# A change to a kernel

A Trainium2 kernel in raw Bass. Each change is traced through the code before it is run; then its result is given, and at the end why.

## The inputs

From the reference program:

~~~python
D_MODEL = 1024
BATCH = 1
SEQ = 256
DEPTH = 2
HEAD_DIM = 64
N_HEADS_A = 4
N_HEADS_B = 4
N_HEADS_C = 4
N_HEADS_D = 4
N_KV_D = 2
DIFF_DIM = HEAD_DIM // 2
IDX_HEADS = 8
IDX_DIM = 64
TOPK_MAX = 256
WINDOW = 128
BLOCK = 128
D_FF = 4 * D_MODEL
D_PLE = 256
ROPE_THETA = 10000.0
EPS = 1e-6
NEG_INF = -1e30
MIX_WIDTH = (N_HEADS_A + N_HEADS_B + N_HEADS_C + N_HEADS_D) * HEAD_DIM
SPLIT_WIDTHS = (
    N_HEADS_A * HEAD_DIM, N_HEADS_A * HEAD_DIM, N_HEADS_A * HEAD_DIM,
    IDX_HEADS * IDX_DIM, IDX_DIM, IDX_HEADS,
    N_HEADS_B * HEAD_DIM, N_HEADS_B * HEAD_DIM, N_HEADS_B * HEAD_DIM,
    N_HEADS_B,
    N_HEADS_C * HEAD_DIM, N_HEADS_C * HEAD_DIM, N_HEADS_C * HEAD_DIM,
    N_HEADS_D * HEAD_DIM, N_KV_D * HEAD_DIM, N_KV_D * HEAD_DIM,
)
D_IN = sum(SPLIT_WIDTHS)
ATTN_GROUPS = ((128, 1), (512, 4), (2048, 16))
N_GROUPS = len(ATTN_GROUPS)
HEADS_PER_GROUP = 6
N_ATTN_HEADS = N_GROUPS * HEADS_PER_GROUP
ATTN_WIDTH = N_ATTN_HEADS * HEAD_DIM
def setup_inputs(seed=0):
    out = dict(first_inputs(seed))
    for name, value in second_inputs(seed + 1).items():
        if name != "x":
            out[name + "_2"] = value
    return out
def setup_inputs(seed=0):
    import zlib
    import numpy as np
    out = dict(_drawn_inputs(seed))
    spreads = {}
    factors = {'lambda_q2': 5.467,
     'diff_subln': 2.851,
     'norm_pre_mlp': 2.765,
     'norm_post_mlp': 2.983,
     'rel_bias_2': 8.0,
     'b_in_2': 8.0,
     'sinks': 4.735}
    for name, (base, spread) in spreads.items():
        noise = np.random.default_rng([zlib.crc32(name.encode()), seed]).standard_normal(out[name].shape)
        drawn = base * np.exp(spread * noise) if base else spread * noise
        out[name] = __import__('jax').numpy.asarray(drawn.astype(out[name].dtype))
    for name, factor in factors.items():
        out[name] = (out[name] * factor).astype(out[name].dtype)
    return out
~~~

## The kernel

This version passes the check below. Parts that the changes do not touch are left out, as marked.

~~~python
import math
from contextlib import ExitStack
import numpy as np
import concourse.bass as bass
from concourse import mybir
F32 = mybir.dt.float32
F32R = mybir.dt.float32r
BF16 = mybir.dt.bfloat16
I32 = mybir.dt.int32
ALU = mybir.AluOpType
ACT = mybir.ActivationFunctionType
AX = mybir.AxisListType
P = 128
DM = 1024
S = 256
TILES = S // P
DEPTH = 2
KB = DM // P
COLS = 512
UK = 4
UNIT = UK * COLS
RAW = 4
PARTS = 2
HD = 64
EPS = 1e-6
LN_EPS = 1e-5
NEG = -1e30
# ... lines 28 to 30 left out
A_Q, A_K, A_V, A_IQ, A_IK, A_IW = 0, 256, 512, 768, 1280, 1344
B_Q, B_K, B_V, B_F = 1352, 1608, 1864, 2120
C_Q, C_K, C_V = 2124, 2380, 2636
D_Q, D_K, D_V = 2892, 3148, 3276
D_IN = 3404
# ... lines 36 to 41 left out
ATTN_W = 1152
HG = 6
GROUPS = ((128, 1), (512, 4), (2048, 16))
RQ0 = 3 * ATTN_W
SEG1 = 7
LAST2 = RQ0 - 6 * COLS
IN2 = 11648
RH, RDV = 4, 512
YA_W = 384
# ... lines 51 to 53 left out
V_RET, V_GATE, V_AP, V_RP, V_OUT, V_FFN, UNITS2 = 14, 30, 46, 48, 56, 60, 104
T_QK, T_JOB, T_MIX, T_N2, T_P, T_MLP, T_PX, TS1 = 4, 11, 30, 34, 38, 40, 56, 60
T2_QK, T2_JOB, T2_YA, T2_RET, T2_YB, T2_M, T2_FX, T2_FFN, TS2 = 4, 13, 31, 34, 42, 50, 54, 58, 80
# ... lines 57 to 70 stand in the diff
    if t <= T2_QK:
        return t
    return t - (T2_YA - T2_QK) - (0 if t <= T2_RET else T2_YB - T2_RET)
class Tally:
    def __init__(self, sem, per, credit=0, step=1):
        self.sem, self.per, self.credit, self.step = sem, per, credit, step
    def at(self, blk, layer, k):
        base = self.credit + (DEPTH * self.per[0] if blk else 0)
        return layer * (self.per[blk] * self.step) + (k + base) * self.step
def constants():
    i = np.arange(P)
    c = {}
    ident = np.eye(P, dtype=np.float32)
    tri = (np.arange(S)[:, None] <= np.arange(S)[None, :]).astype(np.float32)
# ... lines 85 to 91 stand in the diff
                             np.where(i[None] > i[:, None], 0.0, NEG)], 1).astype(np.float32)
# ... lines 93 to 100 left out
    c["c_rot"] = np.ascontiguousarray(np.stack([tile_rows(np.cos(ang)), tile_rows(np.sin(ang))], 1)).astype(np.float32)
# ... lines 102 to 109 left out
    ok = np.concatenate([np.tile((dist >= 0) & (d <= w) & (d % s == 0), (HG, 1)) for w, s in GROUPS])
    c["c_onehot"] = onehot
    c["c_ok"] = np.stack([ok.astype(np.float32), np.where(ok, 0.0, NEG).astype(np.float32)], 1)
    lam0 = np.array([0.8 - 0.6 * math.exp(-0.3 * n) for n in range(DEPTH)])
# ... lines 114 to 120 stand in the diff
        def psum(name, shape):
            return ctx.enter_context(nc.psum_tensor(name, shape, F32))
        def sem(name):
            return ctx.enter_context(nc.semaphore(name))
# ... lines 125 to 128 left out
        XH = sb("XH", [P, KB, S], F32R)
        XL = sb("XL", [P, KB, S], F32R)
        MH = sb("MH", [P, UK, S], F32R)
        ML = sb("ML", [P, UK, S], F32R)
        YH = sb("YH", [P, KB, S], F32R)
        YL = sb("YL", [P, KB, S], F32R)
        gains = sb("gains", [P, 2, DM])
        arena = sb("arena", [P, 17100])
        def room(lo, *dims):
            n = int(np.prod(dims))
            ap = arena[:, lo:lo + n]
            if len(dims) == 1:
                return ap
            names = "abcd"[:len(dims)]
            kw = {names[i]: dims[i] for i in range(1, len(dims))}
            return ap.rearrange(f"p ({' '.join(names)}) -> p {' '.join(names)}", **kw)
        Z = room(0, TILES, D_IN)
        DUP = room(6808, TILES, 384)
        QT = room(7576, 21, S)
        PR = room(12952, 2, 4, S)
        PT = room(15000, 2, TILES, 512)
# ... lines 150 to 156 left out
        TMP = room(2048, TILES, COLS)
# ... lines 158 to 173 stand in the diff
        TMP2 = room(12288, TILES, COLS)
        H2 = room(0, TILES, 256)
        swap = sb("swap", [P, 2, COLS])
        BIN = swap[:]
# ... lines 178 to 188 stand in the diff
        freq = sb("freq", [P, 96])
# ... lines 190 to 199 left out
        mx, nm, ls = (sb(n, [P, 12, 4]) for n in ("mx", "nm", "ls"))
        rl, es, ds_ = (sb(n, [P, 12, 4]) for n in ("rl", "es", "ds_"))
# ... lines 202 to 207 left out
        G = psum("G", [P, 4, 512])
        T = psum("T", [P, 2, 512])
        A = psum("A", [P, 2, 512])
# ... lines 211 to 214 left out
        s_used = Tally(sem("s_used"), (UNITS1, UNITS2), credit=PARTS)
        s_half = Tally(sem("s_half"), (2, 2))
        s_evac = Tally(sem("s_evac"), (CH1, 29), credit=2)
        s_t = Tally(sem("s_t"), (TS1, TS2))
        s_thi = Tally(sem("s_thi"), (TS1 - 26, TS2 - 35))
        s_tfree = Tally(sem("s_tfree"), (TS1, TS2), credit=2)
        s_x = Tally(sem("s_x"), (3, 2), credit=1)
# ... lines 222 to 237 left out
        s_log = Tally(sem("s_log"), (len(JOBS1), len(JOBS2)))
        s_nm = Tally(sem("s_nm"), (len(JOBS1), len(JOBS2)))
        s_exp = Tally(sem("s_exp"), (len(JOBS1), len(JOBS2)), credit=2)
        s_pv = Tally(sem("s_pv"), (len(JOBS1), len(JOBS2)))
        s_o = Tally(sem("s_o"), (len(JOBS1), len(JOBS2)), credit=2)
# ... lines 243 to 245 left out
        s_gain = Tally(sem("s_gain"), (2, 4), step=16)
        s_p = Tally(sem("s_p"), (1, 0), step=16)
        s_pp = Tally(sem("s_pp"), (2, 0), credit=2)
# ... lines 249 to 255 stand in the diff
        s_ro = Tally(sem("s_ro"), (0, RH))
# ... lines 257 to 263 left out
        s_const3 = sem("s_const3")
# ... lines 265 to 268 left out
        s_sin = sem("s_sin")
# ... lines 270 to 279 stand in the diff
                sp.wait_ge(s_lo.sem, s_lo.at(blk, L, u - RAW + 1))
                dst = raw[:, slot, 0:kb * cols].rearrange("p (k n) -> p k n", n=cols)
                return sp.dma_start(dst, src).then_inc(s_raw[slot].sem, 16)
# ... lines 283 to 285 left out
            def const(dst, src, sem_=s_const):
                sp.dma_start(dst, src).then_inc(sem_, 16)
# ... lines 288 to 335 left out
            with sp.Fori(0, DEPTH) as L:
# ... lines 337 to 349 left out
                    w_in_chunks(i, 0, 0, 0)
# ... lines 351 to 376 stand in the diff
# ... lines 377 to 419 left out
        def size(blk, c):
# ... lines 421 to 424 left out
            if c in (V_AP, V_AP + 1):
# ... lines 426 to 434 stand in the diff
# ... lines 435 to 445 left out
        def pair(n):
            return A[:, :, :] if n == 2 else G[:, 2 * n:2 * n + 2, :]
        @block.tensor
        def _(pe):
# ... lines 450 to 467 left out
            def bank_pair(n, cols=COLS):
                return lambda m: pair(n)[:, m, 0:cols]
            def chunk(blk, L, i, c, group, cols=COLS, hx=XH, lx=XL):
                for k in range(2):
                    unit(blk, L, i, c + k, hx, lx, UK * k, UK, cols, bank_pair(group, cols), k == 0, k == 1)
            def transposes(blk, L, i, t, blocks):
                pe.wait_ge(s_tfree.sem, s_tfree.at(blk, L, 2 * i + t - 1))
                for n, src in enumerate(blocks):
                    tr = nc.tensor.transpose(T[:, t % 2, n * P:(n + 1) * P], src, ident[:])
                tr.then_inc(s_t.sem, 1)
            def both(src, blocks):
                return [src[:, m, b * P:(b + 1) * P] for b in blocks for m in range(TILES)]
            def first_chunk(blk, L, c, t, xh, x, group=0):
                for k, (ready, n) in enumerate(((s_xh, xh), (s_x, x))):
                    pe.wait_ge(ready.sem, ready.at(blk, L, n))
                    turn(blk, L, 0, t + 2 * k, X[:, :, k * COLS:(k + 1) * COLS], UK)
                for k in range(2):
                    pe.wait_ge(s_tfree.sem, s_tfree.at(blk, L, t + 2 + 2 * k))
                    unit(blk, L, 0, c + k, XH, XL, UK * k, UK, COLS, bank_pair(group), k == 0, k == 1)
            def second_chunk(blk, L, c, between):
                unit(blk, L, 0, c, XH, XL, 0, UK, COLS, bank_pair(0), True, False)
                between()
                unit(blk, L, 0, c + 1, XH, XL, UK, UK, COLS, bank_pair(0), False, True)
            def turn(blk, L, i, t, src, nblocks, per=2):
                for b in range(0, nblocks, per):
                    transposes(blk, L, i, t + b // per, both(src, range(b, min(b + per, nblocks))))
            def job_outputs(blk, L, q, jobs, t0):
                kind, m, x = jobs[q]
                pe.wait_ge(s_tfree.sem, s_tfree.at(blk, L, t0 + job_end(jobs, q)))
# ... lines 497 to 521 stand in the diff
            pe.wait_ge(s_xin, 64)
            pe.wait_ge(s_bvec, 1)
            def logits1(L, q):
                kind, m, x = JOBS1[q]
# ... lines 526 to 529 left out
                if kind in "CD":
# ... lines 531 to 537 stand in the diff
                    dst = logit(q, u)
                    if kind == "C":
                        qb, kb = 13 + u // 2, 15 + u // 2
                        part = slice(32 * (2 * x + u % 2), 32 * (2 * x + u % 2) + 32)
# ... lines 542 to 555 left out
# ... lines 556 to 574 stand in the diff
                    if beside:
                        beside(q, False)
                    if q < len(jobs):
                        logits(L, q)
                    if beside:
                        beside(q, True)
                    if 1 <= q <= len(jobs):
                        job_turn(blk, L, q - 1, jobs, t0, probs)
                    if q >= 2:
                        job_outputs(blk, L, q - 2, jobs, t0)
# ... lines 585 to 680 left out
            with pe.Fori(0, DEPTH) as L:
                def w_in_chunk(i, c, u):
                    pe.wait_ge(s_evac.sem, s_evac.at(1, L, 2 * i + c - 1))
                    chunk(1, L, i, u, c % 2)
                first_chunk(1, L, 0, 0, 0, 0)
                with pe.Fori(0, 2) as i:
                    for c in range(1, 3):
# ... lines 688 to 703 stand in the diff
                            o = A[:, h % 2, 0:S] if kt == 0 else A[:, h % 2, S:S + P]
                            mm = nc.tensor.matmul(o, QTR[:, 8 + 2 * h + b, kt * P:(kt + 1) * P],
                                                  QTR[:, 2 * h + b, kt * P:S], start=b == 0, stop=b == 1)
                    mm.then_inc(s_sc.sem, 1)
                def outputs(h):
                    v = lambda kt: VR[:, kt, h * RDV:(h + 1) * RDV]
# ... lines 710 to 723 stand in the diff
# ... lines 724 to 782 left out
        def _(act):
            def act_(out_, in_, func, **kw):
                return nc.scalar.activation(out_, in_, func, **kw)
            def hi(blk, L, i, c):
                n, slot = size(blk, c), c % RAW
                act.wait_ge(s_raw[slot].sem, landed(blk, L, i, c))
                act.wait_ge(s_used.sem, s_used.at(blk, L, 4 * i + c - 1))
                act_(whi[:, c % PARTS, 0:n], raw[:, slot, 0:n], ACT.Copy).then_inc(s_hi.sem, 1)
            def his(blk, L, i, *cs):
                for c in cs:
                    hi(blk, L, i, c)
# ... lines 794 to 805 left out
            def turn_copy(blk, L, t, n, dst):
                for b in range(0, n, 2):
# ... lines 808 to 810 left out
                    act_(dst[:, b:b + k, :], T[:, tt % 2, 0:k * S].rearrange("p (k s) -> p k s", s=S),
                         ACT.Copy).then_inc(s_tfree.sem, 1)
            def root(blk, L, k, norm, n):
                act.wait_ge(s_ms.sem, s_ms.at(blk, L, k))
                act_(stat[:, 1, norm, 0:n], stat[:, 0, norm, 0:n], ACT.Sqrt).then_inc(s_sd.sem, 1)
            def exps(blk, L, q, jobs, probs):
# ... lines 817 to 840 stand in the diff
                const(subln, a["diff_subln"].rearrange("l n -> (l n)").partition_broadcast(P))
            act.sem_inc(s_exp.sem, s_exp.credit)
            act.wait_ge(s_tab, 1)
            act_(lsum, lsum, ACT.Exp).then_inc(s_le, 1)
# ... lines 845 to 847 left out
# ... lines 848 to 856 stand in the diff
                hi(0, L, 0, 0)
                turn_hi(0, L, 0, 2, UK, XH[:, UK:KB], gain=prec[:, 0, UK:KB])
                hi(0, L, 0, 1)
                act.wait_ge(s_x.sem, s_x.at(0, L, 0))
# ... lines 861 to 864 left out
                def project(i, c, cols=COLS):
                    act.wait_ge(s_used.sem, s_used.at(0, L, 4 * i + 2 * c + 2))
                    for m in range(TILES):
                        dst = Z[:, m, c * COLS:c * COLS + cols] if isinstance(i, int) else \
                            Z[:, m, bass.ds(i * 1024 + c * COLS, cols)]
                        src = pair(2 if c == CH1 - 1 else c % 2)[:, m, 0:cols]
                        ins = act_(dst, src, ACT.Copy, scale=stat[:, 2, 0, m:m + 1])
                    ins.then_inc(s_evac.sem, 1)
# ... lines 873 to 934 left out
                def inner(i, j, used, bank=0):
                    act.wait_ge(s_used.sem, s_used.at(0, L, 4 * i + used))
                    for m in range(TILES):
                        ins = act_(H[:, m, :], pair(bank)[:, m, :], ACT.Relu, scale=stat[:, 2, 3, m:m + 1])
# ... lines 939 to 945 stand in the diff
# ... lines 946 to 969 left out
            with act.Fori(0, DEPTH) as L:
# ... lines 971 to 974 left out
# ... lines 975 to 988 stand in the diff
                    act.wait_ge(s_evac.sem, s_evac.at(1, L, c + 1))
                    act_(dst, src, func).then_inc(s_sz.sem, 1)
# ... lines 991 to 1031 left out
                root(1, L, 6, 3, 2)
# ... lines 1033 to 1039 stand in the diff
                tt(lamv[:, n * 128:n * 128 + 64], lamv[:, n * 128:n * 128 + 64], lamv[:, n * 128 + 64:n * 128 + 128], ALU.mult)
            pool.drain()
            half = 16
# ... lines 1043 to 1068 left out
            with pool.Fori(0, DEPTH) as L:
# ... lines 1070 to 1077 left out
                ts(cur[:, 8:12], cur[:, 4:8], 1.0 / SCALE["D"], None, ALU.mult).then_inc(s_cur.sem, 1)
# ... lines 1079 to 1089 left out
                pool.wait_ge(s_evac.sem, s_evac.at(0, L, CH1))
                rope(pool, nc.gpsimd, RTP, D_K, 2, HD, 0)
                pool.drain()
                for kv in range(2):
                    for r in range(2):
# ... lines 1095 to 1100 stand in the diff
            def lo(blk, L, i, c):
                n, slot = size(blk, c), c % RAW
                dve.wait_ge(s_hi.sem, s_hi.at(blk, L, 4 * i + c + 1))
                tt(wlo[:, c % PARTS, 0:n], raw[:, slot, 0:n], whi[:, c % PARTS, 0:n].bitcast(F32),
                   ALU.subtract).then_inc(s_lo.sem, 1)
            def los(blk, L, i, *cs):
                for c in cs:
                    lo(blk, L, i, c)
# ... lines 1109 to 1129 left out
            def prep(blk, L, q, jobs):
# ... lines 1131 to 1141 stand in the diff
                if kind == "D":
# ... lines 1143 to 1145 left out
                if kind == "D":
# ... lines 1147 to 1155 stand in the diff
                    nc.vector.tensor_copy(dst[:, q % 2, kt, 0:w], T[:, t % 2, 0:w]).then_inc(s_tfree.sem, 1)
# ... lines 1157 to 1168 stand in the diff
                nc.vector.reciprocal(rl[:, q, :], ls[:, q, :])
                dve.drain()
                src = A[:, q % 2, 0:4 * HD].rearrange("p (u d) -> p u d", d=HD)
# ... lines 1172 to 1184 left out
            def run_jobs(blk, L, jobs, t0, dst, beside=None):
                for q in range(len(jobs) + 2):
                    if q < len(jobs):
                        prep(blk, L, q, jobs)
                    if 1 <= q <= len(jobs):
                        copy_turned(blk, L, q - 1, jobs, t0, dst)
                    if q >= 2:
                        outputs(blk, L, q - 2, jobs)
                    if beside:
                        beside(q)
# ... lines 1195 to 1211 left out
                stt(out=sind[:], in0=turns, scalar=-c, in1=sind[:], op0=ALU.mult, op1=ALU.add)
# ... lines 1213 to 1230 stand in the diff
            dve.drain()
            dve.sem_inc(s_xh.sem, 1)
            dve.sem_inc(s_x.sem, 1)
# ... lines 1234 to 1246 left out
            with dve.Fori(0, DEPTH) as L:
# ... lines 1248 to 1252 left out
                invert(0, L, 1, 0, 2).then_inc(s_rs.sem, 1)
# ... lines 1254 to 1260 stand in the diff
                for r in range(2):
# ... lines 1262 to 1306 left out
                    ts(LF[:, 4], LF[:, 3], -1.0 / SCALE["B"], None, ALU.mult).then_inc(s_lf.sem, 1)
# ... lines 1308 to 1318 left out
                def beside(q):
                    if q == 0:
                        lo(0, L, 0, 13)
                    elif q == 3:
                        dve.wait_ge(s_evac.sem, s_evac.at(0, L, CH1))
                        rope(dve, nc.vector, RT, D_Q, 4, HD, 0).then_inc(s_rope.sem, 1)
                    if q in (0, 1, 4, 5):
                        pick(1, TOPK // 4)
                    if q == 5:
                        mask(1)
                    elif q in (6, 7):
                        lo(0, L, 0, 8 + q)
# ... lines 1331 to 1405 left out
            with dve.Fori(0, DEPTH) as L:
                turn_lo(1, L, 0, 0, KB, XH, XL)
                los(1, L, 0, 0, 1)
# ... lines 1409 to 1433 stand in the diff
                    cos, sin = (rot[:, n].unsqueeze(2).to_broadcast([P, TILES, 2, P]) for n in range(2))
                    u = RTR[:]
                    tt(u[:, 0], x2, sin, ALU.mult)
                    tt(u[:, 1], x1, sin, ALU.mult)
                    dve.drain()
                    tt(x1, x1, cos, ALU.mult)
                    tt(x2, x2, cos, ALU.mult)
                    dve.drain()
# ... lines 1442 to 1459 stand in the diff
                        decayed(2 * (c - 12) + 1)
# ... lines 1461 to 1586 left out
~~~

## The check

Each version is built for the chip and then run in the instruction-level simulator with its race detector on. The run must end, and the outputs must be finite and agree with the reference within bounds. A version can fail by a data race, a semaphore race, a deadlock, NaN or inf, wrong values, a read of memory that it has not written, or a refusal by the build. The simulator fills memory that was never written with NaN and refuses most reads of bytes that still belong to an earlier tile. The race detector takes semaphore waits and drains, with what follows from them, as order. Queue order serves between TensorE's matmuls and transposes, except in the row-tile case below; on another engine it does not order a compute instruction's write after an earlier compute instruction's read, whatever the distance. It also counts as data races, when nothing orders them, two engines on one PSUM bank and 32-partition quadrant, reads included; two matmuls from different row tiles of one tiling mode into one bank and quadrant; and two Pool instructions in which different Q7 cores both read or both write the same 16 partitions, the cores being counted from each operand's start partition. A wait on an engine's compute instruction covers its earlier compute instructions. Most reads of SBUF or PSUM bytes last written under another tensor's name are refused, padding included.

## Change 1, to the kernel above

~~~diff
--- before.py
+++ after.py
@@ -57,14 +57,17 @@
 JOBS1 = [("B", 0, 0), ("A", 0, 0), ("B", 1, 0), ("C", 0, 0), ("C", 1, 0), ("C", 0, 1), ("C", 1, 1),
          ("A", 1, 0), ("D", 0, 0), ("D", 1, 0)]
 Q_TURN_C, Q_TURN_D = 1, 5
-JOBS2 = [("E", m, h) for h in range(HG) for m in range(TILES)]
+JOBS2 = [("E", m, pair) for pair in range(HG // 2) for m in range(TILES)]
+ATT_UNITS = 8
 MIXCOL = {"A": 0, "B": 256, "C": 512, "D": 768}
 SCALE = {"A": HD ** -0.5, "B": HD ** -0.5, "C": (HD // 2) ** -0.5, "D": HD ** -0.5, "E": HD ** -0.5}
 def job_banks(jobs, q):
-    between = 2 * (q >= Q_TURN_C) + 2 * (q >= Q_TURN_D) if jobs is JOBS1 else 0
+    if jobs is JOBS2:
+        return sum(2 * (m + 1) for _, m, _ in jobs[:q])
+    between = 2 * (q >= Q_TURN_C) + 2 * (q >= Q_TURN_D)
     return sum(m + 1 for _, m, _ in jobs[:q]) + between
 def job_end(jobs, q):
-    return job_banks(jobs, q) + jobs[q][1] + 1
+    return job_banks(jobs, q) + (2 if jobs is JOBS2 else 1) * (jobs[q][1] + 1)
 def split_no(blk, t):
     if blk == 0:
         return t if t <= T_QK else t - (T_MIX - T_QK)
@@ -85,7 +88,6 @@
     causal = np.where(np.arange(S)[None, :] <= np.arange(S)[:, None], 0.0, NEG).astype(np.float32)
     tile_rows = lambda a: np.ascontiguousarray(a.reshape(TILES, P, -1).transpose(1, 0, 2))
     c["c_ident"] = ident
-    c["c_flip"] = np.ascontiguousarray(ident[::-1])
     c["c_tri"] = tile_rows(tri)
     c["c_causal"] = tile_rows(causal)
     c["c_masks"] = np.stack([np.where(i[None] <= i[:, None], 0.0, NEG),
@@ -114,7 +116,7 @@
     c["c_lam"] = np.concatenate([lam0, 1.0 - lam0]).astype(np.float32)
     return c
 def program(nc, a, out):
-    bias_rows = nc.dram_tensor("bias_rows", (2, 18, 512), F32R, kind="Internal").ap()
+    bias_rows = nc.dram_tensor("bias_rows", (18, P, 512), F32, kind="Internal").ap()
     with ExitStack() as ctx:
         def sb(name, shape, dt=F32):
             return ctx.enter_context(nc.sbuf_tensor(name, shape, dt))
@@ -158,16 +160,18 @@
         PP = room(4096, TILES, DM)
         SG = room(8192, TILES, COLS)
         PB = room(14400, TILES, D_PLE)
-        Z2 = room(0, TILES, RQ0)
+        ZQK = room(0, TILES, 2 * ATTN_W)
+        ZV = room(4608, TILES, ATTN_W)
         QT2 = room(6912, 18, S)
-        PR2 = room(11520, 2, 3, S)
-        PT2 = room(13056, 2, TILES, 384)
+        PR2 = room(11520, 2, 3, P), room(12288, 2, 3, S)
+        PT2 = room(13824, 2, 1, 384), room(14592, 2, TILES, 384)
+        YA = room(16128, TILES, YA_W)
         BR = YH, YL
         QK = room(0, TILES, 2048)
         VR = room(4096, TILES, 2048)
         QTR = room(8192, 16, S)
         SCT = room(12288, RH, 384)
-        RTR = room(13056, 2, TILES, 2, P)
+        RTR = gains[:].rearrange("p a b -> p (a b)")[:, 0:1024].rearrange("p (a m h d) -> p a m h d", a=2, m=TILES, h=2)
         GZ = room(8192, TILES, COLS)
         SZ = room(9216, TILES, COLS)
         M = room(10240, TILES, DM)
@@ -178,11 +182,12 @@
         tri = swap[:, 0].rearrange("p (m s) -> p m s", m=TILES)
         causal = swap[:, 1].rearrange("p (m s) -> p m s", m=TILES)
         ident = sb("ident", [P, P])
-        flip = sb("flip", [P, P], F32R)
         identb = sb("identb", [P, P], BF16)
         maskb = sb("maskb", [P, 2, P], BF16)
         amask = sb("amask", [P, TILES, S], BF16)
         decay = sb("decay", [P, RH, 2, P])
+        rowsb = decay[0:18].rearrange("p a b c -> p (a b c)")[:, 0:512]
+        rowsb_of = lambda g: decay[HG * g:HG * g + HG].rearrange("p a b c -> p (a b c)")[:, 0:512]
         rot = sb("rot", [P, 2, TILES, P])
         cosd = sb("cosd", [P, TILES, 96])
         sind = sb("sind", [P, TILES, 96])
@@ -249,7 +254,7 @@
         s_sg = Tally(sem("s_sg"), (4, 0))
         s_sgf = Tally(sem("s_sgf"), (2, 0), credit=1)
         s_bin = [Tally(sem(f"s_bin{n}"), (0, n0), step=16) for n, n0 in ((0, 12), (1, 11))]
-        s_br = [Tally(sem(f"s_br{n}"), (0, 6), step=32) for n in (0, 1)]
+        s_br = [Tally(sem(f"s_br{n}"), (0, 2 - n), step=16) for n in (0, 1)]
         s_rot = Tally(sem("s_rot"), (0, 4))
         s_sc = Tally(sem("s_sc"), (0, RH))
         s_sd2 = Tally(sem("s_sd2"), (0, RH))
@@ -270,10 +275,13 @@
         s_bmm = sem("s_bmm")
         s_bvec = sem("s_bvec")
         s_brow = sem("s_brow")
+        s_dec = sem("s_dec")
+        s_seen = sem("s_seen")
+        s_tile = sem("s_tile")
         s_le = sem("s_le")
         s_out = sem("s_out")
         block = ctx.enter_context(nc.Block())
-        N_CONST, N_CONST2 = 7, 5
+        N_CONST, N_CONST2 = 7, 4
         @block.sync
         def _(sp):
             def unit(blk, L, u, src, kb, cols, slot):
@@ -351,26 +359,16 @@
                 for k in range(2):
                     unit(1, L, 12 + k, rows(w, L, 512 * k, UK, 6 * COLS, LAST2), UK, LAST2, k)
                 bias_in(6, 6 * COLS, LAST2, 0)
-                sp.wait_ge(s_x.sem, s_x.at(1, L, 0))
-                for n, name in enumerate(("ln1_g_2", "ln1_b_2")):
-                    sp.dma_start(gains[:, n:n + 1, :], a[name][bass.ds(L, 1), :].partition_broadcast(P)).then_inc(
-                        s_gain.sem, 16)
                 w_in_chunks(0, V_RET, 7, RQ0, 1)
-                sp.wait_ge(s_brow, 32)
-                sp.wait_ge(s_t.sem, s_t.at(1, L, T2_QK))
-                for q, (_, m, h) in enumerate(JOBS2):
-                    if q >= 2:
-                        sp.wait_ge(s_log.sem, s_log.at(1, L, q - 1))
-                    n = (m + 1) * P
-                    for part in range(2):
-                        src = bass.AP(bias_rows.tensor, (18 * part + h) * 512 + (1 - m) * P,
-                                      [[1, P], [HG * 512, 3], [1, n]]).bitcast(F32)
-                        sp.dma_start(BR[part][:, 3 * (q % 2):3 * (q % 2) + 3, 0:n].bitcast(F32), src).then_inc(s_br[q % 2].sem, 16)
                 with sp.Fori(0, 3) as i:
                     w_in_chunks(i, V_RET + 2, 8, RQ0 + COLS)
                 w_in_chunks(0, V_RET + 14, 14, RQ0 + 7 * COLS, 1)
                 with sp.Fori(0, 4) as i:
                     w_in_chunks(i, V_GATE, 15, RQ0 + 8 * COLS)
+                sp.wait_ge(s_rot.sem, s_rot.at(1, L, 4))
+                for n, name in enumerate(("ln1_g_2", "ln1_b_2")):
+                    sp.dma_start(gains[:, n:n + 1, :], a[name][bass.ds(L, 1), :].partition_broadcast(P)).then_inc(
+                        s_gain.sem, 16)
                 for n in range(2):
                     unit(1, L, V_AP + n, rows(a["w_attn_proj_2"], L, 0, 3, n * COLS, COLS), 3, COLS, (V_AP + n) % RAW)
                 for n in range(8):
@@ -426,9 +424,13 @@
                 return 3 * COLS
             small_unit = c >= UNITS2 - 2 or (c >= V_FFN + 4 and c % RAW < 2)
             return 2 * COLS if small_unit else UNIT
-        def logit_set(q):
-            g = G[:, 2 * (q % 2):2 * (q % 2) + 2, :]
-            return g.rearrange("p b (u s) -> p (b u) s", s=S)
+        def logit_set(q, x):
+            m = JOBS2[q][1]
+            n = (m + 1) * P
+            g = G[:, 2 * x:2 * x + 2, :].rearrange("p b s -> p (b s)")
+            return g[:, 0:3 * n].rearrange("p (g s) -> p g s", g=3)
+        def heads_out(q):
+            return T[:, (T2_JOB + job_end(JOBS2, q)) % 2, 0:P]
         def logit(q, u):
             return G[:, 2 * (q % 2) + u % 2, u // 2 * S:(u // 2 + 1) * S]
         def rope(eng, engine, scratch, col, heads, d, tab):
@@ -497,25 +499,36 @@
                 if jobs is JOBS1 and q == 0:
                     pe.wait_ge(s_evac.sem, s_evac.at(0, L, CH1))
                 pe.wait_ge(s_o.sem, s_o.at(blk, L, q - 1))
-                for u in range(3 if kind == "E" else 4):
+                if kind == "E":
+                    for h in range(2):
+                        for g in range(3):
+                            for kt in range(m + 1):
+                                mm = nc.tensor.matmul(heads_out(q)[:, h * HD:(h + 1) * HD],
+                                                      PT2[m][:, h, kt, g * P:(g + 1) * P],
+                                                      ZV[:, kt, (g * HG + 2 * x + h) * HD:][:, 0:HD],
+                                                      start=g == 0 and kt == 0, stop=g == 2 and kt == m)
+                    mm.then_inc(s_pv.sem, 1)
+                    return
+                for u in range(4):
                     for kt in range(m + 1):
-                        if kind == "E":
-                            v = Z2[:, kt, 2 * ATTN_W + (u * HG + x) * HD:][:, 0:HD]
-                            mm = nc.tensor.matmul(A[:, q % 2, 0:HD], PT2[:, q % 2, kt, u * P:(u + 1) * P], v,
-                                                  start=(u == 0 and kt == 0), stop=(u == 2 and kt == m))
-                        else:
-                            col = {"A": A_V + u * HD, "B": B_V + u * HD, "D": D_V + u // 2 * HD,
-                                   "C": C_V + (2 * (u // 2) + x) * HD}[kind]
-                            mm = nc.tensor.matmul(A[:, q % 2, u * HD:(u + 1) * HD], PT[:, q % 2, kt, u * P:(u + 1) * P],
-                                                  Z[:, kt, col:col + HD], start=kt == 0, stop=kt == m)
+                        col = {"A": A_V + u * HD, "B": B_V + u * HD, "D": D_V + u // 2 * HD,
+                               "C": C_V + (2 * (u // 2) + x) * HD}[kind]
+                        mm = nc.tensor.matmul(A[:, q % 2, u * HD:(u + 1) * HD], PT[:, q % 2, kt, u * P:(u + 1) * P],
+                                              Z[:, kt, col:col + HD], start=kt == 0, stop=kt == m)
                 mm.then_inc(s_pv.sem, 1)
             def job_turn(blk, L, q, jobs, t0, probs):
                 kind, m, _ = jobs[q]
                 pe.wait_ge(s_exp.sem, s_exp.at(blk, L, q + 1))
                 for kt in range(m + 1):
                     t = t0 + job_banks(jobs, q) + kt
-                    transposes(blk, L, 0, t, [probs[:, q % 2, u, kt * P:(kt + 1) * P]
-                                              for u in range(3 if kind == "E" else 4)])
+                    transposes(blk, L, 0, t, [probs[:, q % 2, u, kt * P:(kt + 1) * P] for u in range(4)])
+            def pair_turn(L, q, kt):
+                m = JOBS2[q][1]
+                pe.wait_ge(s_exp.sem, s_exp.at(1, L, q + 1))
+                pe.wait_ge(s_o.sem, s_o.at(1, L, q))
+                for h in range(2):
+                    t = T2_JOB + job_banks(JOBS2, q) + 2 * kt + h
+                    transposes(1, L, 0, t, [PR2[m][:, h, g, kt * P:(kt + 1) * P] for g in range(3)])
             pe.wait_ge(s_bconst, 48)
             nc.tensor.matmul(T[0:18, 0, :], arena[0:32, 256:274], arena[0:32, 512:1024], start=True, stop=True).then_inc(s_bmm, 1)
             pe.sem_inc(s_used.sem, s_used.credit)
@@ -531,7 +544,7 @@
                     q0 = Q_TURN_C if kind == "C" else Q_TURN_D
                     pe.wait_ge(s_tfree.sem, s_tfree.at(0, L, T_JOB + job_banks(JOBS1, q0)))
                 if kind == "B":
-                    pe.wait_ge(s_const3, 64)
+                    pe.wait_ge(s_const3, 48)
                     pe.wait_ge(s_lf.sem, s_lf.at(0, L, 3))
                 pe.wait_ge(s_exp.sem, s_exp.at(0, L, q - 1))
                 for u in range(4):
@@ -556,19 +569,15 @@
                     mm = nc.tensor.matmul(dst[:, m * P:n], identb[:], maskb[:, 0], start=False, stop=True)
                 mm.then_inc(s_log.sem, 1)
             def logits2(L, q):
-                _, m, h = JOBS2[q]
+                _, m, j = JOBS2[q]
                 n = (m + 1) * P
-                part = slice(HD * (h % 2), HD * (h % 2) + HD)
-                pe.wait_ge(s_exp.sem, s_exp.at(1, L, q - 1))
-                pe.wait_ge(s_br[q % 2].sem, s_br[q % 2].at(1, L, q // 2 + 1))
-                dst = logit_set(q)
+                pe.wait_ge(s_nm.sem, s_nm.at(1, L, q))
                 for g in range(3):
-                    b = 3 * g + h // 2
-                    nc.tensor.matmul(dst[:, g, 0:n], QT2[part, b, m * P:(m + 1) * P], QT2[part, 9 + b, 0:n],
-                                     start=True, stop=False)
-                    for b_part in range(2):
-                        mm = nc.tensor.matmul(dst[:, g, 0:n], flip[:], BR[b_part][:, 3 * (q % 2) + g, 0:n],
-                                              start=False, stop=b_part == 1)
+                    for h in range(2):
+                        part = slice(HD * h, HD * (h + 1))
+                        b = 3 * g + j
+                        mm = nc.tensor.matmul(logit_set(q, h)[:, g, :], QT2[part, b, m * P:(m + 1) * P],
+                                              QT2[part, 9 + b, 0:n], start=True, stop=True)
                 mm.then_inc(s_log.sem, 1)
             def run_jobs(blk, L, jobs, t0, logits, probs, beside=None):
                 for q in range(len(jobs) + 2):
@@ -688,16 +697,26 @@
                         w_in_chunk(i, c, 2 * c)
                 w_in_chunk(0, 5, 10)
                 pe.wait_ge(s_evac.sem, s_evac.at(1, L, 5))
-                turn(1, L, 0, T2_QK, Z2, 18)
-                chunk(1, L, 0, 12, 2, LAST2)
-                def v_there(q, logits_made):
-                    if q == 2 and logits_made:
-                        pe.wait_ge(s_evac.sem, s_evac.at(1, L, SEG1))
-                pe.wait_ge(s_tfree.sem, s_tfree.at(1, L, T2_JOB))
-                pe.wait_ge(s_evac.sem, s_evac.at(1, L, 6))
-                run_jobs(1, L, JOBS2, T2_JOB, logits2, PR2, v_there)
-                pe.wait_ge(s_o.sem, s_o.at(1, L, len(JOBS2)))
-                turn(1, L, 0, T2_YA, Z2, 3, per=1)
+                turn(1, L, 0, T2_QK, ZQK, 18)
+                chunk(1, L, 0, 12, 0, LAST2)
+                def ret_unit(u):
+                    if u == 0:
+                        pe.wait_ge(s_tfree.sem, s_tfree.at(1, L, T2_JOB))
+                    elif u % 2 == 0:
+                        pe.wait_ge(s_evac.sem, s_evac.at(1, L, SEG1 + u // 2))
+                    unit(1, L, 0, V_RET + u, XH, XL, UK * (u % 2), UK, COLS, bank_pair(2), u % 2 == 0, u % 2 == 1)
+                ret_unit(0)
+                pe.wait_ge(s_evac.sem, s_evac.at(1, L, SEG1))
+                for q in range(len(JOBS2) + 2):
+                    if q >= 2:
+                        job_outputs(1, L, q - 2, JOBS2, T2_JOB)
+                    if q < len(JOBS2):
+                        logits2(L, q)
+                    if 1 <= q <= len(JOBS2):
+                        for kt in range(JOBS2[q - 1][1] + 1):
+                            pair_turn(L, q - 1, kt)
+                    if q + 1 < ATT_UNITS:
+                        ret_unit(q + 1)
                 def scores(h):
                     for kt in range(TILES):
                         for b in range(2):
@@ -710,14 +729,14 @@
                     nc.tensor.matmul(A[:, 0], SCT[:, h, 0:P], v(0), start=True, stop=True)
                     nc.tensor.matmul(A[:, 1], SCT[:, h, P:S], v(0), start=True, stop=False)
                     nc.tensor.matmul(A[:, 1], SCT[:, h, S:S + P], v(1), start=False, stop=True).then_inc(s_ro.sem, 1)
-                with pe.Fori(0, 2) as i:
-                    for c in range(2):
-                        w_in_chunk(i, SEG1 + c, V_RET + 2 * c)
                 w_in_chunk(0, 11, V_RET + 8)
+                pe.wait_ge(s_o.sem, s_o.at(1, L, len(JOBS2)))
+                turn(1, L, 0, T2_YA, YA, 3, per=1)
                 pe.wait_ge(s_rot.sem, s_rot.at(1, L, 4))
                 turn(1, L, 0, T2_RET, QK, 16)
                 w_in_chunk(0, 12, V_RET + 10)
                 pe.wait_ge(s_tfree.sem, s_tfree.at(1, L, T2_YB))
+                pe.wait_ge(s_evac.sem, s_evac.at(1, L, 11))
                 scores(0)
                 scores(1)
                 w_in_chunk(0, 13, V_RET + 12)
@@ -817,24 +836,32 @@
                 kind, m, _ = jobs[q]
                 n = (m + 1) * P
                 act.wait_ge(s_nm.sem, s_nm.at(blk, L, q + 1))
-                src = logit_set(q)
-                if kind == "E":
-                    act_(probs[:, q % 2, :, 0:n], src[:, 0:3, 0:n], ACT.Exp, bias=nm[:, q, 0:1], scale=SCALE[kind],
-                         accum_out=ls[:, q, 0:1]).then_inc(s_exp.sem, 1)
-                    return
                 if kind == "D":
                     act_(es[:, q, :], ds_[:, q, :], ACT.Exp)
                 for u in range(4):
                     ins = act_(probs[:, q % 2, u, 0:n], logit(q, u)[:, 0:n], ACT.Exp, bias=nm[:, q, u:u + 1],
                                scale=SCALE[kind], accum_out=ls[:, q, u:u + 1])
                 ins.then_inc(s_exp.sem, 1)
+            def pair_exps(L, q):
+                m = JOBS2[q][1]
+                act.wait_ge(s_nm.sem, s_nm.at(1, L, q + 1))
+                for h in range(2):
+                    ins = act_(PR2[m][:, h], PR2[m][:, h], ACT.Exp, bias=nm[:, q, h:h + 1], scale=SCALE["E"],
+                               accum_out=ls[:, q, h:h + 1])
+                ins.then_inc(s_exp.sem, 1)
+            def pair_copies(L, q):
+                m = JOBS2[q][1]
+                for kt in range(m + 1):
+                    for h in range(2):
+                        t = T2_JOB + job_banks(JOBS2, q) + 2 * kt + h
+                        act.wait_ge(s_t.sem, s_t.at(1, L, t + 1))
+                        act_(PT2[m][:, h, kt], T[:, t % 2, 0:384], ACT.Copy).then_inc(s_tfree.sem, 1)
             def const(dst, src, sem_=s_const2):
                 act.dma_start(dst, src).then_inc(sem_, 16)
             with nc.allow_non_contiguous_dma(reason="small parameters"):
                 const(arena[0:32, 256:274], a["rel_bias_2"], s_bconst)
                 const(arena[0:32, 512:1024], a["c_onehot"], s_bconst)
                 const(arena[0:18, 1024:2048].rearrange("p (a b) -> p a b", a=2), a["c_ok"], s_bconst)
-                const(arena[:, 2560:2688], a["c_flip"])
                 const(room(0, 2, P), a["c_masks"])
                 const(bforget, a["b_forget"].rearrange("l n -> (l n)").partition_broadcast(P))
                 const(sink, a["sinks"].rearrange("l n -> (l n)").partition_broadcast(P))
@@ -848,9 +875,8 @@
             act_(sind[:], sind[:], ACT.Sin).then_inc(s_sin, 1)
             act.wait_ge(s_xin, 64)
             act.wait_ge(s_bvec, 1)
-            for n in range(2):
-                act.dma_start(bias_rows[n].bitcast(F32), BR[n][0:18, 0:2, :].rearrange("p k s -> p (k s)").bitcast(
-                    F32)).then_inc(s_brow, 16)
+            for g in range(3):
+                act.dma_start(bias_rows[g::3], rowsb_of(g).unsqueeze(1).to_broadcast([HG, P, 512])).then_inc(s_brow, 16)
             with act.Fori(0, DEPTH) as L:
                 act.wait_ge(s_cur.sem, s_cur.at(0, L, 1))
                 turn_hi(0, L, 0, 0, UK, XH, gain=prec[:, 0])
@@ -939,7 +965,6 @@
                     ins.then_inc(s_act.sem, 1)
                 hi(0, L, 0, U_MLP + 2)
                 inner(0, 0, U_MLP + 2, 2)
-                act.wait_ge(s_brow, 32)
                 turn_hi(0, L, 0, T_P, 2, YH, per=1)
                 hi(0, L, 0, U_MLP + 3)
                 turn_hi(0, L, 0, T_MLP, UK, MH)
@@ -975,14 +1000,15 @@
                 his(1, L, 0, 10, 11, 12)
                 turn_copy(1, L, T2_QK, 18, QT2)
                 hi(1, L, 0, 13)
-                for q in range(len(JOBS2)):
-                    exps(1, L, q, JOBS2, PR2)
-                    if q in (2, 4):
-                        hi(1, L, 0, 13 + q // 2)
+                his(1, L, 0, V_RET, V_RET + 1)
+                for q in range(len(JOBS2) + 2):
+                    if 1 <= q <= len(JOBS2):
+                        pair_copies(L, q - 1)
+                    hi(1, L, 0, V_RET + 2 + q)
+                    if q < len(JOBS2):
+                        pair_exps(L, q)
+                hi(1, L, 0, V_RET + 10)
                 turn_hi(1, L, 0, T2_YA, 3, MH, per=1)
-                with act.Fori(0, 2) as i:
-                    his(1, L, i, V_RET + 2, V_RET + 3, V_RET + 4, V_RET + 5)
-                hi(1, L, 0, V_RET + 10)
                 turn_copy(1, L, T2_RET, 16, QTR)
                 his(1, L, 0, *range(V_RET + 11, V_GATE + 2))
                 def gate(c, func, dst, src):
@@ -1033,7 +1059,7 @@
         @block.gpsimd
         def _(pool):
             tt, ts = nc.gpsimd.tensor_tensor, nc.gpsimd.tensor_scalar
-            for dst, src in ((tri, "c_tri"), (causal, "c_causal"), (decay[:], "c_decay"), (rot[:], "c_rot")):
+            for dst, src in ((tri, "c_tri"), (causal, "c_causal"), (rot[:], "c_rot")):
                 pool.dma_start(dst, a[src]).then_inc(s_const3, 16)
             pool.wait_ge(s_const, 16 * N_CONST)
             for n in range(2):
@@ -1095,6 +1121,17 @@
                         ins = nc.gpsimd.tensor_copy(DUP[:, :, P + (2 * kv + r) * HD:P + (2 * kv + r + 1) * HD],
                                                     Z[:, :, D_K + kv * HD:D_K + (kv + 1) * HD])
                 ins.then_inc(s_prope.sem, 1)
+            pool.wait_ge(s_brow, 48)
+            pool.dma_start(decay[:], a["c_decay"]).then_inc(s_dec, 16)
+            with pool.Fori(0, DEPTH) as L:
+                def bias_tiles(j, free):
+                    pool.wait_ge(*free)
+                    pool.sem_inc(s_tile, 1)
+                    src = bass.AP(bias_rows.tensor, 6 * j * P * 512 + P - 1, [[511, P], [P * 512, 6], [1, S]])
+                    pool.dma_start(BR[j % 2][:, 0:6, :].bitcast(F32), src).then_inc(s_br[j % 2].sem, 16)
+                bias_tiles(0, (s_t.sem, s_t.at(1, L, T2_QK)))
+                bias_tiles(1, (s_t.sem, s_t.at(1, L, T2_QK)))
+                bias_tiles(2, (s_nm.sem, s_nm.at(1, L, 2)))
         @block.vector
         def _(dve):
             tt, ts, stt = nc.vector.tensor_tensor, nc.vector.tensor_scalar, nc.vector.scalar_tensor_tensor
@@ -1131,11 +1168,6 @@
                 kind, m, _ = jobs[q]
                 n = (m + 1) * P
                 dve.wait_ge(s_log.sem, s_log.at(blk, L, q + 1))
-                if kind == "E":
-                    nc.vector.tensor_reduce(mx[:, q, 0:1], logit_set(q)[:, 0:3, 0:n], AX.XY, ALU.max)
-                    dve.drain()
-                    ts(nm[:, q, 0:1], mx[:, q, 0:1], -SCALE[kind], None, ALU.mult).then_inc(s_nm.sem, 1)
-                    return
                 g = G[:, 2 * (q % 2):2 * (q % 2) + 2, :].rearrange("p b (h s) -> p h b s", s=S)
                 nc.vector.tensor_reduce(mx[:, q, :].rearrange("p (h b) -> p h b", b=2), g[:, :, :, 0:n], AX.X, ALU.max)
                 dve.drain()
@@ -1147,9 +1179,29 @@
                     dve.drain()
                     ins = tt(ds_[:, q, :], cur[:, 4:8], nm[:, q, :], ALU.add)
                 ins.then_inc(s_nm.sem, 1)
+            def pair_prep(L, q):
+                _, m, j = JOBS2[q]
+                if m == 0:
+                    dve.wait_ge(s_br[j % 2].sem, s_br[j % 2].at(1, L, j // 2 + 1))
+                dve.wait_ge(s_log.sem, s_log.at(1, L, q + 1))
+                dve.sem_inc(s_seen, 1)
+                for h in range(2):
+                    bias = BR[j % 2][:, 3 * h:3 * h + 3, P * (1 - m):S].bitcast(F32)
+                    nc.vector.tensor_tensor_reduce(PR2[m][:, h], logit_set(q, h), bias, 1.0, 2 * NEG, ALU.add, ALU.max,
+                                                   mx[:, q, h:h + 1])
+                dve.drain()
+                ts(nm[:, q, 0:2], mx[:, q, 0:2], -SCALE["E"], None, ALU.mult).then_inc(s_nm.sem, 1)
+            def pair_outputs(L, q):
+                _, m, j = JOBS2[q]
+                dve.wait_ge(s_pv.sem, s_pv.at(1, L, q + 1))
+                nc.vector.reciprocal(rl[:, q, 0:2], ls[:, q, 0:2])
+                dve.drain()
+                tt(YA[:, m, 2 * j * HD:2 * (j + 1) * HD].rearrange("p (h d) -> p h d", h=2),
+                   heads_out(q).rearrange("p (h d) -> p h d", h=2),
+                   rl[:, q, 0:2].unsqueeze(2).to_broadcast([P, 2, HD]), ALU.mult).then_inc(s_o.sem, 1)
             def copy_turned(blk, L, q, jobs, t0, dst):
                 kind, m, _ = jobs[q]
-                w = (3 if kind == "E" else 4) * P
+                w = 4 * P
                 for kt in range(m + 1):
                     t = t0 + job_banks(jobs, q) + kt
                     dve.wait_ge(s_t.sem, s_t.at(blk, L, t + 1))
@@ -1157,12 +1209,6 @@
             def outputs(blk, L, q, jobs):
                 kind, m, x = jobs[q]
                 dve.wait_ge(s_pv.sem, s_pv.at(blk, L, q + 1))
-                if kind == "E":
-                    nc.vector.reciprocal(rl[:, q, 0:1], ls[:, q, 0:1])
-                    dve.drain()
-                    ts(Z2[:, m, x * HD:(x + 1) * HD], A[:, q % 2, 0:HD], rl[:, q, 0:1], None,
-                       ALU.mult).then_inc(s_o.sem, 1)
-                    return
                 if kind == "D":
                     tt(ls[:, q, :], ls[:, q, :], es[:, q, :], ALU.add)
                     dve.drain()
@@ -1213,18 +1259,11 @@
             dve.drain()
             ts(sind[:], sind[:], 3.1415925, -3.1415925, ALU.min, ALU.max).then_inc(s_ang, 1)
             dve.wait_ge(s_const2, 16 * N_CONST2)
-            nc.vector.tensor_copy(flip[:], arena[:, 2560:2688])
             ok = arena[0:18, 1024:2048].rearrange("p (a b) -> p a b", a=2)
-            rowsb = arena[0:18, 2048:2560]
             dve.wait_ge(s_bmm, 1)
             tt(rowsb, T[0:18, 0, :], ok[:, 0], ALU.mult)
             dve.drain()
-            tt(rowsb, rowsb, ok[:, 1], ALU.add)
-            dve.drain()
-            parts = [b[0:18, 0:2, :].rearrange("p k s -> p (k s)") for b in BR]
-            nc.vector.tensor_copy(parts[0], rowsb)
-            dve.drain()
-            tt(parts[1], rowsb, parts[0].bitcast(F32), ALU.subtract).then_inc(s_bvec, 1)
+            tt(rowsb, rowsb, ok[:, 1], ALU.add).then_inc(s_bvec, 1)
             nc.vector.tensor_copy(maskb[:], room(0, 2, P))
             dve.wait_ge(s_xin, 64)
             nc.vector.tensor_copy(identb[:], ident[:])
@@ -1254,7 +1293,7 @@
                 los(0, L, 0, *range(2, 8))
                 dve.wait_ge(s_evac.sem, s_evac.at(0, L, 3))
                 dve.wait_ge(s_rot0, 1)
-                dve.wait_ge(s_const3, 64)
+                dve.wait_ge(s_const3, 48)
                 rope(dve, nc.vector, RT, A_IQ, 9, HD, 0)
                 ts(IW[:], Z[:, :, A_IW:A_IW + IDX_HEADS], IDX_HEADS ** -0.5 * HD ** -0.5, None, ALU.mult)
                 dve.drain()
@@ -1409,25 +1448,23 @@
                 def project(i, c, dst, cols=COLS):
                     dve.wait_ge(s_used.sem, s_used.at(1, L, 4 * i + 2 * c + 2))
                     dve.wait_ge(s_bin[c % 2].sem, s_bin[c % 2].at(1, L, i + c // 2 + 1))
-                    bank = 2 if c == SEG1 - 1 else c % 2
+                    bank = 2 if SEG1 <= c < SEG1 + ATT_UNITS // 2 else c % 2
                     tt(dst, pair(bank)[:, :, 0:cols], BIN[:, c % 2, 0:cols].unsqueeze(1).to_broadcast([P, TILES, cols]),
                        ALU.add).then_inc(s_evac.sem, 1)
                 with dve.Fori(0, 2) as i:
                     for c in range(2):
                         los(1, L, i, 2 * c + 2, 2 * c + 3)
-                        project(i, c, Z2[:, :, bass.ds(i * 1024 + c * COLS, COLS)])
+                        project(i, c, ZQK[:, :, bass.ds(i * 1024 + c * COLS, COLS)])
                 los(1, L, 0, 10, 11)
-                project(0, 4, Z2[:, :, 4 * COLS:5 * COLS])
+                dve.wait_ge(s_used.sem, s_used.at(1, L, 10))
+                dve.wait_ge(s_bin[0].sem, s_bin[0].at(1, L, 3))
+                half = BIN[:, 0, :].unsqueeze(1).to_broadcast([P, TILES, COLS])
+                tt(ZQK[:, :, 2048:2304], pair(0)[:, :, 0:256], half[:, :, 0:256], ALU.add)
+                tt(ZV[:, :, 0:256], pair(0)[:, :, 256:512], half[:, :, 256:512], ALU.add).then_inc(s_evac.sem, 1)
                 lo(1, L, 0, 12)
-                project(0, 5, Z2[:, :, 5 * COLS:6 * COLS])
+                project(0, 5, ZV[:, :, 256:768])
                 lo(1, L, 0, 13)
-                def beside(q):
-                    if q == 1:
-                        project(0, 6, Z2[:, :, 6 * COLS:6 * COLS + LAST2], LAST2)
-                    elif q in (3, 5):
-                        lo(1, L, 0, 14 + q // 5)
-                run_jobs(1, L, JOBS2, T2_JOB, PT2, beside)
-                turn_lo(1, L, 0, T2_YA, 3, MH, ML, per=1)
+                project(0, 6, ZV[:, :, 768:1152], LAST2)
                 def rotate(i, c):
                     x = QK[:, :, bass.ds(i * 1024 + c * COLS, COLS)].rearrange("p m (h e d) -> p m h e d", e=2, d=P)
                     x1, x2 = x[:, :, :, 0], x[:, :, :, 1]
@@ -1442,18 +1479,30 @@
                     tt(x1, x1, u[:, 0], ALU.subtract)
                     ins = tt(x2, x2, u[:, 1], ALU.add)
                     return ins
-                with dve.Fori(0, 2) as i:
-                    for c in range(2):
-                        los(1, L, i, V_RET + 2 + 2 * c, V_RET + 3 + 2 * c)
-                        project(i, SEG1 + c, QK[:, :, bass.ds(i * 1024 + c * COLS, COLS)])
+                los(1, L, 0, V_RET, V_RET + 1)
+                dve.wait_ge(s_dec, 16)
+                for q in range(len(JOBS2) + 2):
+                    c = q // 2
+                    if q >= 2:
+                        pair_outputs(L, q - 2)
+                    if q % 2:
+                        project(0, SEG1 + c, QK[:, :, c * COLS:(c + 1) * COLS])
+                    if q < len(JOBS2):
+                        pair_prep(L, q)
+                    lo(1, L, 0, V_RET + 2 + q)
+                    if q % 2:
                         dve.drain()
-                        rotate(i, c).then_inc(s_rot.sem, 1)
+                        rotate(0, c).then_inc(s_rot.sem, 1)
+                lo(1, L, 0, V_RET + 10)
+                turn_lo(1, L, 0, T2_YA, 3, MH, ML, per=1)
+                lo(1, L, 0, V_RET + 11)
                 def decayed(h):
                     dve.wait_ge(s_sc.sem, s_sc.at(1, L, h + 1))
                     tt(SCT[:, h, 0:S], A[:, h % 2, 0:S], decay[:, h].rearrange("p a b -> p (a b)"), ALU.mult)
                     tt(SCT[:, h, S:S + P], A[:, h % 2, S:S + P], decay[:, h, 0], ALU.mult).then_inc(s_sd2.sem, 1)
                 for c in range(11, 15):
-                    los(1, L, 0, 2 * c + 2, 2 * c + 3)
+                    if c > 11:
+                        los(1, L, 0, 2 * c + 2, 2 * c + 3)
                     project(0, c, VR[:, :, (c - 11) * COLS:(c - 10) * COLS])
                     if c in (12, 13):
                         decayed(2 * (c - 12))
~~~

### Trace

1. Hunks in order.
- JOBS2 becomes 6 pair jobs; `job_banks` and `job_end` double for it.
- `c_flip` and `flip` go; `bias_rows` is (18, P, 512) F32.
- The arena map changes: ZQK, ZV, PR2, PT2 and YA are new rooms, and RTR sits in `gains`.
- `rowsb` is a view of `decay`; `s_br` counts 2 and 1 per layer, step 16; `s_dec`, `s_seen`, `s_tile` are new; N_CONST2 is 4.
- SP: the bias loads go, and the ln1 gains load moves behind `s_rot`.
- `logit_set` and `heads_out` are G banks and T.
- PE: pair outputs, `pair_turn`, `logits2`, and ret units interleaved in A.
- ACT: `pair_exps`, `pair_copies`, three `s_brow` DMAs, hi order.
- Pool: decay load and bias tiles.
- DVE: `pair_prep`, `pair_outputs`, split project 4, new loop.

2. Counts. T2_JOB=13 and T2_YA=31 leave 18 turns; three pairs of 2+4 give 18. The const2 list now reads masks, b_forget, sinks, subln: 4. `s_const3` has three DMAs: 48. `s_brow` has three: 48. All agree.

3. Arena. ZQK 0..4608, ZV ..6912, QT2 ..11520, PR2[0] ..12288, PR2[1] ..13824, PT2[0] ..14592, PT2[1] ..16128, YA ..16896, under 17100. The concurrently live overlaps are QK (0..4096) over ZQK, and later VR, QTR and SCT. The first QK write, project 7, waits for s_used 16, whose units 14 and 15 follow the ZQK turns on PE. VR's m=1 half starts at 6144 inside ZV; project 11 waits for s_used 24, and units 22 and 23 come after `job_outputs` of job 5. QTR over PR2[0] waits for the T2_RET transposes, later still.

4. Are the bias values the same? `decay[HG*g:...]` goes to `bias_rows[g::3]`, so row 3h+g holds group g, head h. Pair j starts at row 6j, and BR index 3h+g matches `3 * h:3 * h + 3`. Element p,s is at 511p+127+s, which is row copy p, column 127-p+s, from 0 to 382. The old flipped read with offset (1-m)*128 gave the same, and the new slice `P * (1 - m):S` supplies that offset. The highest offset stays in the tensor.

5. Who orders rowsb? DVE writes `decay[0:18]`, then s_bvec; ACT waits for it and issues the DMAs; Pool waits for `s_brow` 48 before loading c_decay and before reading `bias_rows`. DVE waits for s_dec 16 before `decayed`. Removing ACT's `s_brow` wait before YH is harmless: YH is no longer that DMA's source.

6. BR slots. j=0 goes to YH, j=1 to YL, j=2 to YH. j=2 waits for s_nm 2, so jobs 0 and 1 have read YH, and DVE had already passed the s_br[0] wait for 1. The increments for 1 and 2 cannot mix. YL is waited at 1. Next layer's j=0 waits for s_t at 4 turns of that layer, after all the previous layer's PE reads. `s_seen` and `s_tile` are never waited on.

7. Logits banks. m=1: n=256, groups at 0, 256, 512, none crossing a bank; m=0: 384 in one bank. h=0 reads partitions 0..63 into G[0:2], h=1 reads 64..127 into G[2:4]. Do row tiles meet in a bank? No, x separates them. Rewriting G for job q waits for s_nm q, which DVE signals after both reads. Chunk 12 is in G[0:2], matching project 6 (bank 0), and PE waits for evac 7 before the first logits.

8. T reuse. Every `job_end` is even, so heads_out is T[1]. In iteration q PE waits for s_tfree at 13+job_end(q-2), all copies done, then writes T[1]. `pair_turn(q-1)` waits for s_o at q-1 outputs, so DVE has read T[1]. For q=2: copies of t=13 and 14 done, output 0, then turns 15 to 18 after s_o 1. At the end s_o 6 precedes the YA turn at t=31 (bank 1). Within the bank, h=0 finishes accumulating before h=1's start flag clears the bits; the Trainium skill's PSUM page warns only of groups open together.

9. PR2 and PT2 reuse. `pair_prep(q)` follows `pair_outputs(q-2)`, whose s_pv comes after PE's turns of q-2. `pair_copies(q')` waits on turns issued after `job_outputs(q'-1)`, hence after reads of PT2 by q'-2. PE completes in order. The exp in place is ordered by s_nm, and PE by s_exp.

10. A and ret units. u=0: units 14 and 15 are chunk 7, evacuated in DVE iteration 1. u=2 waits for evac 8, u=4 for 9, u=6 for 10. Project c from 7 to 10 uses bank 2. Scores reuse A after evac 11. Chunk 11 in G[2:4]: evac 10 comes before `pair_prep(5)` on DVE, but PE has already waited for s_exp 6 in `pair_turn(5)`, which closes that gap.

11. Deadlock by hand. PE iteration q needs lo(15+q), produced in DVE iteration q-1. ACT hi(16+q) needs units through 14+q, issued in PE iteration q-1. Iteration 3: job 1 outputs, logits 3 after nm 3, turn 2 after exp 3 and s_o 2 (DVE iteration 3 start), then unit 18 after evac 8 (same DVE iteration). Iteration 7: outputs of job 5, project 10 with units 20, 21 issued by PE iteration 6. After it, hi(24) needs unit 22, and lo(25) waits for ACT's T2_RET copies, which need only YA's turn_lo, placed earlier. SP needs lo(u-4), always behind; the `bias_in` body is left out, but an evac wait of c-1 fits.

12. RTR in `gains`. SP loads ln1 gains after s_rot 4, the last rotate; rotates are separated by `dve.drain()`. The gains readers are in left-out lines. Units 46 and on wait behind s_rot only after lo(42), so no cycle.

13. Values and legality. `tensor_tensor_reduce` takes one PSUM and one SBUF input, writes SBUF, and starts its max at -2e30 below any masked sum. Scale and bias match the old combined logits. PV column `(g * HG + 2 * x + h) * HD` ends at 1152. The project 4 split puts columns 2304..2559 into ZV 0..255, then 256 and 768 continue. YA columns follow the head order. The positional signature is the builder's and is not printed. Drains stand between mx and nm, and rl and its use.

14. Weighing. No fault was found. The riskiest new access is heads_out in T[1] between transposes, closed by `pe.wait_ge(s_o.sem, s_o.at(1, L, q))`. Remaining doubt is the builder's handling of the new reduce and the left-out gains readers. The forecast is a pass.

Verdict before the run: it passes the check (chance of passing: 77 in 100).

### Result

The version failed with a semaphore race.

~~~text
SemaphoreRace: PE (I-3661) waits for semaphore $111 s_tfree >= 156, which can be met by DVE (I-8021) (incremented it to 156) and also by Activation (I-6218) (incremented it to 157): on hardware the wait may pass after either.
~~~

## Trying a fix

For block 1, `s_tfree.at` adds 2 + 2 * 60 = 122, so 156 is k = 34 in layer 0: the wait of turn 35, the second of `turn(1, L, 0, T2_RET, QK, 16)`. The count to 156 is meant to be turn 33, the last YA turn, freed by DVE in `turn_lo`. 157 is turn 34, freed by Activation in `turn_copy`. Turn 34 waits only for 155, so Activation can free it before DVE frees turn 33, whose bank turn 35 overwrites. The old order put ret chunks, whose weight splits follow `turn_lo` on DVE, between the two turns. The change moved them ahead of the YA turn; `s_rot` 4 also precedes `turn_lo`. PE must see 34 frees before turn 34; a wait there orders Activation's increment afterwards. The other printed handover, T2_JOB to T2_YA, is closed by `job_outputs` waiting for 31.

~~~diff
--- before.py
+++ after.py
@@ -734,4 +734,5 @@
                 turn(1, L, 0, T2_YA, YA, 3, per=1)
                 pe.wait_ge(s_rot.sem, s_rot.at(1, L, 4))
+                pe.wait_ge(s_tfree.sem, s_tfree.at(1, L, T2_RET))
                 turn(1, L, 0, T2_RET, QK, 16)
                 w_in_chunk(0, 12, V_RET + 10)
~~~

Before turn 34 only DVE can supply the last counts up to 156, and Activation's 157 then comes after the new wait, so turn 35 has one possible source. No count changes. DVE reaches `turn_lo` after `lo(24)`, which needs only units that PE issues before the YA turn, so no cycle arises. The `T2_YB` handover already has such a wait. The remaining risk is a second fault in the large change that this message hid, likely around left-out lines. Chance of passing: 73 in 100.

The patched version passed the check.

The run confirms that the added wait closes the race; the patched version was not run on a chip. The patch cures the fault, giving up only turn 34's overlap with DVE's last YA free. The body of `turn_lo` is left out, so that it makes the increment to 156 is read from its place in the order; the message gives only the engine and the count. Two wordings need correcting. Not all ret chunks split after `turn_lo`: old `lo(1, L, 0, 14 + q // 5)` came before it. Nor is "The other printed handover" the only other one: `first_chunk` and `T2_YB` wait too.

## Why change 1 failed

The rule is the check's: an increment that a wait did not count may not be able to meet it in place of one that it counted. An uncounted one is safe if ordered after the wait or after the counted increments. Before the change, the third to fifth ret chunks' `s_evac` waits (8, 9, 10) and `s_rot` 4 were met by DVE work after `turn_lo`. A chip could be harmed likewise: turn 33 could be overwritten under DVE's read.

The trace in hindsight. Step 8 checked T reuse only among the job turns and stopped at "s_o 6 precedes the YA turn at t=31". The handover from YA to RET, t = 33 to 35, was visited by no step for its counts. Step 11 passed it with "which need only YA's turn_lo, placed earlier", which settles a deadlock question but not who may supply the count. Its "unit 18 after evac 8" is a slip: unit 18 is u = 4 and waits for 9, as step 10 has it; DVE iteration 3 supplies that with project 8, so the order found there stands. It was assumed that `s_tfree` at t - 1 identifies the freed bank, though the freeing engine changes there.

The printed code showed it: ACT runs `turn_hi(1, L, 0, T2_YA, 3, MH, per=1)` and goes straight to `turn_copy`, and PE has only the `s_rot` 4 wait between the two turns. The `w_in_chunk(0, 11, V_RET + 8)` wait stands before the YA turn, so it covers no free of a YA turn. Step 14's "No fault was found" falls with this. The job handover that step 8 did close is sound: `job_outputs` waits for every free of its job.

To carry over. When a change removes or moves work between two engines' increments of one semaphore, check for each wait on it that an increment which the wait does not count is ordered after that wait or after the increments that it counts.
